# A change to a kernel

A Trainium2 kernel in raw Bass. Each change is traced through the code before it is run; then its result is given, and at the end why.

## The inputs

From the reference program:

~~~python
D_MODEL = 1024
BATCH = 1
SEQ = 256
DEPTH = 2
CHUNK = 64
Q_BLOCK = 128
HEAD_DIM = 64
D_MIX = D_MODEL
A_HEADS = 6
A_LEFT_CHUNKS = 8
A_REL_MAX = 128
A_NUM_REL = CHUNK + A_REL_MAX
B_HEADS = 5
IDX_HEADS = 8
IDX_DIM = 32
TOPK_MAX = 256
C_HEADS = 5
C_Q_RANK = 384
C_KV_RANK = 256
C_NOPE = 64
C_ROPE = 32
C_V = 64
D_FF = 2816
ROPE_THETA = 10000.0
EPS = 1e-6
NEG = -1e30
A_W = A_HEADS * HEAD_DIM
B_W = B_HEADS * HEAD_DIM
C_W = C_HEADS * C_V
IN_SIZES = (A_W, A_W, A_W, B_W, B_W, B_W, IDX_HEADS * IDX_DIM, IDX_DIM, IDX_HEADS,
            C_Q_RANK, C_KV_RANK, C_ROPE)
D_IN = 3 * A_W + 3 * B_W + IDX_HEADS * IDX_DIM + IDX_DIM + IDX_HEADS + C_Q_RANK + C_KV_RANK + C_ROPE
DEPTH_2 = 1
CTX_LEN = 256
GRID_W = 64
ML_WIDTH = D_MODEL // 2
ML_HEADS = 4
ML_HEAD_DIM = ML_WIDTH // ML_HEADS
ML_CHUNK = 128
GLA_WIDTH = D_MODEL - ML_WIDTH
GLA_HEADS = 4
GLA_DV = GLA_WIDTH // GLA_HEADS
GLA_KEY_WIDTH = GLA_WIDTH // 2
GLA_DK = GLA_KEY_WIDTH // GLA_HEADS
GLA_RANK = 16
def setup_inputs(seed=0):
    out = dict(first_inputs(seed))
    for name, value in second_inputs(seed + 1).items():
        if name != "x":
            out[name + "_2"] = value
    return out
def setup_inputs(seed=0):
    import zlib
    import numpy as np
    out = dict(_drawn_inputs(seed))
    spreads = {}
    factors = {'a_rel_bias': 3.405,
     'c_q_norm': 8.0,
     'c_kv_norm': 6.835,
     'ffn2_norm': 3.423,
     'b_mod_2': 2.813,
     'norm1_g_2': 7.836,
     'ml_norm_g_2': 64.0,
     'gla_alpha_b_2': 7.131,
     'gla_norm_g_2': 21.65,
     'norm2_g_2': 52.08,
     'norm_f_g_2': 8.463,
     'ml_conv_w_2': 6.406}
    for name, (base, spread) in spreads.items():
        noise = np.random.default_rng([zlib.crc32(name.encode()), seed]).standard_normal(out[name].shape)
        drawn = base * np.exp(spread * noise) if base else spread * noise
        out[name] = jnp.asarray(drawn.astype(out[name].dtype))
    for name, factor in factors.items():
        out[name] = (out[name] * factor).astype(out[name].dtype)
    return out
~~~

## The kernel

This version passes the check below. Parts that the changes do not touch are left out, as marked.

~~~python
import numpy as np
import concourse.bass as bass
from concourse import mybir
from contextlib import ExitStack
F32 = mybir.dt.float32
U32 = mybir.dt.uint32
F32R = mybir.dt.float32r
ALU = mybir.AluOpType
ACT = mybir.ActivationFunctionType
AX = mybir.AxisListType
NEG = -1e30
LOW = -3e38
# ... lines 13 to 15 left out
        self.sem, self.n, self.k = sem, 0, 0
    def up(self):
        self.n += 1
        return self.sem, 1
    def last(self):
        return self.sem, self.n
    def next(self):
        self.k += 1
        return self.sem, self.k
# ... lines 25 to 27 left out
    def up(self):
        self.n += 16
        return self.sem, 16
    def next(self):
        self.k += 16
        return self.sem, self.k
# ... lines 34 to 41 left out
        self.base, self.at, self.end = base, at, end
# ... lines 43 to 49 left out
        self.n, self.src, self.shape, self.slot, self.split = n, src, shape, slot, split
        self.stage, self.freed, self.after = stage, freed, after
def build(nc, A, out):
    ctx = ExitStack()
    with ctx:
# ... lines 55 to 60 left out
        PB = [ctx.enter_context(nc.psum_tensor(f"PB{i}", [128, 512], F32)) for i in range(8)]
        NS, SLOT, BIGN = 5, 2240, 18460
        with (nc.sbuf_tensor("RAW", [128, NS * SLOT], F32) as RAW, nc.sbuf_tensor("HTF", [128, 8192], F32) as HTF,
# ... lines 64 to 66 left out
        HTR = sb("HTR", 128, 8192, dt=F32R)
# ... lines 68 to 71 left out
        X = sb("X", 128, 2, 1024)
        CST = sb("CST", 128, 768)
        IDENT, J, J8 = CST[:, 0:128], CST[:, 128:256], CST[:, 256:384]
# ... lines 75 to 78 left out
        SM = sb("SM", 128, 256)
# ... lines 80 to 84 left out
        v_step, s_step = sig("v_step"), sig("s_step")
# ... lines 86 to 99 left out
        def plan(src, shape, freed, after, split=True, stage=None, slots=NS):
# ... lines 101 to 134 left out
        def plan_out(w, base, slots=NS):
# ... lines 136 to 169 left out
        FFN, HYB = [None] * 4, [None] * 2
        for l in range(2):
            FFN[2 * l] = plan_ffn(2 * l)
            HYB[l] = plan_hybrid(l)
            FFN[2 * l + 1] = plan_ffn(2 * l + 1)
        SECOND = plan_second()
        FAR_HIGH, FAR_LOW = [], []
        first_of = {i: FFN[i]["gate"][0].n for i in range(4)}
# ... lines 178 to 184 stand in the diff
            while hi < min(t.n + 2 + ahead, len(TILES)) and loaded(hi):
                hi += 1
            while lo < min(t.n + 1 + ahead, hi):
                lo += 1
            assert lo > t.n
            FAR_HIGH.append(hi)
            FAR_LOW.append(lo)
        made = {"high": 0, "low": 0}
        def highs(e, t):
            while made["high"] < FAR_HIGH[t.n]:
                u = TILES[made["high"]]
                made["high"] += 1
                if u.split:
                    e.wait_ge(slot_in[u.slot].sem, 16 * u.visit)
                    e.activation(u.h, u.raw, ACT.Copy).then_inc(*high_done.up())
# ... lines 200 to 208 left out
        def mm3(e, o, ls, rs):
            for k, ((lh, ll), (rh, rl)) in enumerate(zip(ls, rs)):
                e.matmul(o, lh, rh, start=k == 0, stop=False)
                e.matmul(o, lh, rl, start=False, stop=False)
                last = e.matmul(o, ll, rh, start=False, stop=k == len(ls) - 1)
            return last
# ... lines 215 to 231 left out
        def setup_sync(e):
            e.dma_start(X[:, :, :], A["x"].rearrange("o (b p) n -> p (o b) n", p=128)).then_inc(*x_in.up())
# ... lines 234 to 249 left out
        def setup_tensor(e):
            e.wait_ge(cst_in.sem, N_CST)
            e.transpose(PB[0][:, 0:nrow], ROWS[0:nrow, :], IDENT[0:nrow, 0:nrow])
            e.transpose(PB[1][:, 0:64], ROWS2[0:64, :], IDENT[0:64, 0:64]).then_inc(*rows_turned.up())
# ... lines 254 to 271 left out
        SQ, RSTD = SM[:, 64:68], SM[:, 68:70]
# ... lines 273 to 276 left out
        def sqrt_ready(e):
            e.wait_ge(*sqrt_tried.last())
            e.activation(SM[0:1, 70:71], ONES[0:1, 0:1], ACT.Sqrt).then_inc(*sqrt_tried.up())
        def squares_scalar(e, pieces, ready, x_before, hn):
            sqrt_ready(e)
            for b, lo, hi, n in pieces:
                e.wait_ge(ready.sem, x_before + n)
                e.activation(hn[:, b, lo:hi], X[:, b, lo:hi], ACT.Square, scale=1.0 / 32,
                             accum_out=SQ[:, 2 * b + (lo > 0):2 * b + (lo > 0) + 1]).then_inc(*sq_done.up())
        def sqrt_scalar(e, dst):
            e.wait_ge(*ms_done.next())
            e.activation(dst, dst, ACT.Sqrt).then_inc(*rs_done.up())
        counted = {"sq": 0}
        def rstd_vector(e, pieces):
# ... lines 291 to 295 left out
            e.reciprocal(RSTD, RSTD).then_inc(*ms_done.up())
        def rstd_of(e, views, n, dst, junk):
# ... lines 298 to 302 left out
            e.tensor_scalar(dst, dst, 1.0 / n, EPS, ALU.mult, ALU.add).then_inc(*v_step.up())
            e.wait_ge(*v_step.last())
            e.reciprocal(dst, dst).then_inc(*ms_done.up())
        def normed_vector(e, pieces, hn):
            rstd_vector(e, pieces)
            e.wait_ge(*rs_done.next())
            for j in range(4):
                q = slice(j * 256, (j + 1) * 256)
                e.tensor_scalar(hn[:, 1, q], X[:, 1, q], RSTD[:, 1:2], None, ALU.mult).then_inc(*hn_v.up())
        def normed_scalar(e, pieces, ready, x_before, hn):
# ... lines 313 to 315 left out
            for j in range(4):
                q = slice(j * 256, (j + 1) * 256)
                e.activation(hn[:, 0, q], X[:, 0, q], ACT.Copy, scale=RSTD[:, 0:1]).then_inc(*hn_s.up())
# ... lines 319 to 335 left out
        def turn_scalar(e, gain, banks):
            turn_count["s"] += 1
            for kc in range(8):
                e.wait_ge(turned.sem, 8 * (turn_count["s"] - 1) + kc + 1)
                hd, _, ps = turned_views(kc, banks)
                e.activation(hd, ps, ACT.Copy, scale=1.0 if gain is None else gain(kc)).then_inc(*ht_high.up())
        def turn_vector(e, gain, banks):
            turn_count["v"] += 1
            for kc in range(8):
                e.wait_ge(*ht_high.next())
                hd, ld, ps = turned_views(kc, banks)
# ... lines 347 to 367 left out
        def mm3_arriving(e, groups):
            turn_count["p"] += 1
            ends = []
            for k in range(8):
                e.wait_ge(ht_low.sem, 8 * (turn_count["p"] - 1) + k + 1)
                for o, ls, rs in groups:
                    (lh, ll), (rh, rl) = ls[k], rs[k]
                    e.matmul(o, lh, rh, start=k == 0, stop=False)
                    e.matmul(o, lh, rl, start=False, stop=False)
                    last = e.matmul(o, ll, rh, start=False, stop=k == 7)
                    if k == 7:
                        ends.append(last)
            return ends
        def turned_halves(s):
            return [(HTH[:, k, s], HTL[:, k, s]) for k in range(8)]
# ... lines 383 to 403 left out
        def ffn_tensor(e, i):
            base = 22 * i
# ... lines 406 to 423 left out
            for f in range(22):
# ... lines 425 to 435 left out
                for x, (w, done) in enumerate(((wg, gate_done), (wu, up_done))):
# ... lines 437 to 440 left out
                    mm3(e, bank[:, x * 256:(x + 1) * 256], weight_halves(w, q), HT).then_inc(*done.up())
# ... lines 442 to 461 left out
        def ffn_vector(e, i, pieces):
            l, which = i // 2, i % 2 + 1
            base = 22 * i
# ... lines 465 to 479 left out
            for f in range(22):
# ... lines 481 to 487 left out
                if f >= 3:
                    e.wait_ge(down_done.sem, base + f - 2)
# ... lines 490 to 528 left out
            for b in range(2):
                for h in range(2):
                    e.wait_ge(*(down_done.at(base + 22) if b and h else group_done.next()))
                    xv = X[:, b, h * 512:(h + 1) * 512]
                    e.scalar_tensor_tensor(xv, PB[2 * b + h][:, :], 0.5, xv, ALU.mult, ALU.add).then_inc(*x_done.up())
        def ffn_scalar(e, i, pieces, ready, x_before):
            l, which = i // 2, i % 2 + 1
            base = 22 * i
# ... lines 537 to 544 left out
            for f in range(22):
# ... lines 546 to 549 left out
                e.wait_ge(up_done.sem, base + f + 1)
                if f >= 3:
                    e.wait_ge(prod_done.sem, base + f - 2)
# ... lines 553 to 559 left out
        win_read = sig("win_read")
# ... lines 561 to 564 left out
        dots_done, scored = sig("dots_done"), sig("scored")
        b_roped, selected, p_step = sig("b_roped"), sig("selected"), sig("p_step")
        heads_turned, heads_read = sig("heads_turned"), sig("heads_read")
        att_scored, att_shift, att_exp = sig("att_scored"), sig("att_shift"), sig("att_exp")
        att_turned, att_copied = sig("att_turned"), sig("att_copied")
        att_summed, att_out = sig("att_summed"), sig("att_out")
        ot_turned, ot_high, ot_low = sig("ot_turned"), sig("ot_high"), sig("ot_low")
        bias_in, bias_masked = arrival("bias_in"), sig("bias_masked")
        c = Region(BIG, 0, BIGN)
        H, O, WB = c(2, 3080), c(2, 1024), c(6, 256)
        H_HN = O
        LTH, LTL = Region(BIGR, c.at, BIGN)(5, 256), Region(BIGR, c.at + 1280, BIGN)(5, 256)
        lt = Region(BIG, c.at, c.at + 2560)
        SCR, WRK, SEL, TMP = lt(2, 256), lt(2, 256), lt(2, 256), lt(2, 256)
# ... lines 579 to 585 stand in the diff
        tmp = Region(BIG, 6160, 6160 + 2048)
        RT, IK = (tmp(640), tmp(640)), tmp(2, 4, 32)
        RT_LATE = (H[:, 0, 2408:3048], H[:, 1, 2408:3048])
        WI = SM[:, 16:32].rearrange("p (b h) -> p b h", b=2)
        M8 = SM[:, 32:48].rearrange("p (b m) -> p b m", b=2)
        FREE = HTF[:, :].rearrange("p (i n) -> p i n", n=512)[:, :, 256:512]
        FREED = HTF[:, :].rearrange("p (i n) -> p i n", n=512)[:, :, 0:256]
        FREEDR = HTR[:, :].rearrange("p (i n) -> p i n", n=512)[:, :, 0:256]
# ... lines 594 to 602 stand in the diff
            S1 = ROPE[:, b, off + d:off + d + h].unsqueeze(1).broadcast_to([128, nh, h])
            S2 = ROPE[:, b, off + d + h:off + 2 * d].unsqueeze(1).broadcast_to([128, nh, h])
            t1 = rt[0][:, 0:nh * d].rearrange("p (n d) -> p n d", d=d)
# ... lines 606 to 612 left out
        HEADS = []
        for dst, base, w, sc in ((AQ, 0, 384, 0.125), (AK, 384, 384, 1.0), (CQ, 0, 0, float(96 ** -0.5)), (CK, 0, 0, 1.0),
                                 (BQ, 1152, 320, 0.125), (BK, 1472, 320, 1.0)):
            if w:
                for k0, k1 in ((0, 2), (2, 3)):
                    m = min(128, w - k0 * 128)
                    HEADS.append((dst[0:m, k0:k1, :], [H[:, b, base + k * 128:base + k * 128 + m]
                                                       for k in range(k0, k1) for b in range(2)], sc))
            else:
                src = QC if dst is CQ else KC
# ... lines 623 to 674 stand in the diff
                    p, b = a
                    w, n = t["in"][p], 2 * p + b
# ... lines 677 to 690 stand in the diff
                    for k in range(5):
                        for b in range(2):
                            last = e.transpose(PB[4 + k // 2][:, (k % 2) * 256 + b * 128:(k % 2) * 256 + (b + 1) * 128],
                                               LN[:, b, k * 128:(k + 1) * 128], IDENT)
                    last.then_inc(*latent_turned.up())
                elif what == "index_turn":
# ... lines 697 to 725 left out
                elif what == "dots":
# ... lines 727 to 731 left out
                    else:
                        e.wait_ge(scored.sem, 2 * l + 1)
                    for h in range(8):
                        r = slice(32 * (h % 4), 32 * (h % 4) + 32)
                        last = e.matmul(dot_place(b, h), IQT[r, h // 4, b * 128:(b + 1) * 128], IKT[r, 0:128 * (b + 1)],
                                        start=True, stop=True)
                    last.then_inc(*dots_done.up())
                elif what == "heads":
                    if a[0] == 0:
                        e.wait_ge(win_read.sem, 22 * l + 14)
# ... lines 742 to 803 stand in the diff
                    m, b, h = a
                    w, s, q = t["out"][m // 2], slice(b * 128, (b + 1) * 128), slice(h * 512, (h + 1) * 512)
                    if (b, h) == (0, 0):
                        e.wait_ge(ot_low.sem, 8 * l + m + 1)
                        if m % 2 == 0:
                            tile_ready(e, w)
                        if m == 0:
                            e.wait_ge(win_read.sem, 22 * l + 22)
                            e.wait_ge(heads_read.sem, 14 * l + 14)
                    o = PB[2 * b + h][:, :]
                    e.matmul(o, OTH[:, m % 4, s], w.h[:, OUT_ROW[m], q], start=m == 0, stop=False)
                    e.matmul(o, OTH[:, m % 4, s], w.l[:, OUT_ROW[m], q], start=False, stop=False)
                    last = e.matmul(o, OTL[:, m % 4, s], w.h[:, OUT_ROW[m], q], start=False, stop=m == 7)
                    if (b, h) == (1, 1):
# ... lines 818 to 823 stand in the diff
            n = 0
            for j in range(4):
                w = tiles[j]
                tile_ready(e, w)
                if j == 0:
                    for x in mm3_arriving(e, [(PB[4 + b][:, 0:256], turned_halves(slice(b * 128, (b + 1) * 128)),
                                               weight_halves(w, slice(0, 256))) for b in range(2)]):
# ... lines 831 to 840 left out
        def project_out_vector(e, tiles, gate):
            for j in range(4):
                lows(e, tiles[j])
                for b in range(2):
                    bank = PB[4 + (2 * j + b) % 4][:, 0:256]
                    xv = X[:, b, j * 256:(j + 1) * 256]
# ... lines 847 to 849 left out
                    e.tensor_tensor(xv, xv, bank, ALU.add).then_inc(*x_done.up())
        def project_out_scalar(e, tiles):
            for j in range(4):
# ... lines 853 to 859 stand in the diff
            junk = LN.rearrange("p b n -> p (b n)")
            gains = [col("c_q_norm", l * 3 + k) if k < 3 else col("c_kv_norm", l * 2 + k - 3) for k in range(5)]
            def index_scores(b):
                nk = 128 * (b + 1)
                if b == 1:
                    e.wait_ge(win_read.sem, 22 * l + 6)
# ... lines 866 to 868 left out
                dst = SCR[:, b, 0:nk]
                e.wait_ge(*dots_done.next())
                e.tensor_scalar(dst, dot_place(b, 0), 0.0, WI[:, b, 0:1], ALU.max, ALU.mult).then_inc(*v_step.up())
                e.tensor_scalar(TMP[:, 1, 0:nk], dot_place(b, 1), 0.0, WI[:, b, 1:2], ALU.max, ALU.mult).then_inc(*v_step.up())
                weighted = v_step.last()
                for h in range(1, 8):
# ... lines 875 to 880 left out
                    e.tensor_tensor(dst, dst, TMP[:, h % 2, 0:nk], ALU.add).then_inc(*v_step.up())
                    weighted = following
                e.wait_ge(*v_step.last())
                e.memset(SCR[0:64, b, nk - 64:nk], NEG).then_inc(*scored.up())
            def selection(r_):
                src_ = SCR if r_ == 0 else WRK
                if r_ == 0:
                    e.wait_ge(*scored.last())
                for b in range(2):
                    nk = 128 * (b + 1)
                    if r_:
                        e.wait_ge(*replaced[b])
                    e.max(M8[:, b, :], src_[:, b, 0:nk]).then_inc(*v_step.up())
                maxed = v_step.n
                for b in range(2):
                    nk = 128 * (b + 1)
                    e.wait_ge(v_step.sem, maxed - 1 + b)
                    e.match_replace(WRK[:, b, 0:nk], M8[:, b, :], src_[:, b, 0:nk], LOW).then_inc(*v_step.up())
                    replaced[b] = v_step.last()
                if r_ == 7:
                    e.wait_ge(*v_step.last())
                    for b in range(2):
                        nk = 128 * (b + 1)
                        x = e.tensor_scalar(SEL[:, b, 0:nk], WRK[:, b, 0:nk], -2e38, NEG, ALU.is_gt, ALU.mult)
                    x.then_inc(*selected.up())
            replaced = [None, None]
            for what, *a in ORDER:
                if what == "prod":
# ... lines 909 to 911 left out
                    if a == [3, 0]:
                        e.wait_ge(win_read.sem, 22 * l + 6)
# ... lines 914 to 922 left out
                elif what == "latent_turn":
                    e.wait_ge(*latent_turned.next())
                    for k in range(5):
                        ps = PB[4 + k // 2][:, (k % 2) * 256:(k % 2) * 256 + 256]
# ... lines 927 to 929 left out
                    for k in range(5):
                        ps = PB[4 + k // 2][:, (k % 2) * 256:(k % 2) * 256 + 256]
# ... lines 932 to 934 left out
                elif what == "index_turn":
                    lows(e, t["uq"])
                    e.wait_ge(index_turned.sem, 2 * l + 2)
                    e.tensor_copy(IKT, PB[4][:, 0:256]).then_inc(*ik_done.up())
                elif what == "uq":
                    lows(e, t["ukv"])
                    for b in range(2):
                        e.wait_ge(*wq_done.next())
                        e.tensor_copy(QC[:, b, :], PB[2 + b][:, 0:480]).then_inc(*qc_done.up())
                elif what == "dots":
# ... lines 945 to 972 stand in the diff
            for b in range(2):
                for h in range(2):
                    e.wait_ge(*(chunk_done.at(8 * l + 8) if b and h else group_done.next()))
                    xv = X[:, b, h * 512:(h + 1) * 512]
# ... lines 977 to 990 stand in the diff
                    if a == [3, 1]:
                        sqrt_scalar(e, SM[:, 0:2])
# ... lines 993 to 999 stand in the diff
                    e.wait_ge(index_turned.sem, 2 * l + 1)
                    e.activation(IQT.rearrange("p k n -> p (k n)"), PB[7][:, 0:512], ACT.Copy).then_inc(*iq_done.up())
                elif what == "uq":
                    highs(e, t["ukv"])
                elif what == "ukv":
                    for b in range(2):
                        for h in range(2):
                            e.wait_ge(*wkv_done.next())
                            e.activation(KV[:, b, h * 320:(h + 1) * 320], PB[5 + h][:, 0:320], ACT.Copy).then_inc(*kv_done.up())
                elif what == "heads":
                    for g in range(*a):
                        dst, srcs, sc = HEADS[g]
                        e.wait_ge(heads_turned.sem, 14 * l + g + 1)
                        if g == 10:
                            e.wait_ge(win_done.sem, 22 * l + 22)
# ... lines 1015 to 1040 stand in the diff
            e.wait_ge(bias_in.sem, 16 * (l + 1))
            e.memset(WB[64:128, :, 192:256], NEG).then_inc(*bias_masked.up())
            e.wait_ge(*bias_masked.last())
            e.wait_ge(win_read.sem, 22 * l + 8)
            for b in range(2):
                rope(e, H[:, b, 2112:2400].rearrange("p (n d) -> p n d", d=32), 9, 32, b, 128, RT).then_inc(*p_step.up())
                rope(e, H[:, b, 3048:3080].rearrange("p (n d) -> p n d", d=32), 1, 32, b, 128, RT).then_inc(*p_step.up())
# ... lines 1048 to 1059 left out
            e.wait_ge(win_read.sem, 22 * l + 22)
# ... lines 1061 to 1073 left out
        QR, KR = Region(BIG, AT_A, AT_A + 3072)(4, 256), Region(BIG, AT_A + 1024, AT_A + 3072)(4, 512)
        D64, W2 = Region(BIG, AT_A, AT_A + 512)(512), Region(BIG, AT_A + 512, AT_A + 1024)(512, parts=32)
        QT, KT, KTOK = reg(4, 256), reg(4, 512), reg(4, 512)
# ... lines 1077 to 1084 left out
        USES, USE = [], {}
        def use(name, dst, width, engine=None, parts=128, scale=1.0, heads=False):
# ... lines 1087 to 1134 left out
        def evacuate(e, me, *names):
            for name in names:
                _, engine, dst, src, scale, _ = USES[USE[name]]
                if engine == me:
# ... lines 1139 to 1142 left out
                    elif me == "V":
                        e.tensor_scalar(dst, src, scale, None, ALU.mult).then_inc(*bank_read_v.up())
                    else:
                        e.activation(dst, src, ACT.Copy, scale=scale).then_inc(*bank_read_s.up())
# ... lines 1147 to 1224 left out
        def mixer_vector(e):
# ... lines 1226 to 1240 left out
            def convolved(x, h):
                src, dst, h0, nt = ((QR, QT, 0, 256), (KR, KT, 4, 512))[x]
# ... lines 1243 to 1393 left out
        late = Region(HTF, 5000, 6128)
# ... lines 1395 to 1398 left out
        CP, NAT = tmp(4, 5, 8), tmp(4, 5, 8)
# ... lines 1400 to 1487 left out
        CS = [tmp(4, 129), tmp(4, 129)]
# ... lines 1489 to 1491 left out
        HM = tmp(2, 4, 128)
# ... lines 1493 to 1534 left out
        def mlstm_vector(e):
            e.wait_ge(*nat_done.last())
            n_state = n_out = 0
            for kind, d, c in STEPS:
                b = ORD[d][c]
                if kind == "state":
# ... lines 1541 to 1543 left out
                    for p in range(2):
                        e.wait_ge(*state_full.next())
                        for h in range(2):
                            hh = 2 * p + h
                            src, dst = PB[p][:, h * 129:(h + 1) * 129], CS[d][:, hh, :]
# ... lines 1549 to 1579 left out
                for hh in range(4):
                    dst = HM[:, b, hh, :]
# ... lines 1582 to 1586 left out
        def mlstm_scalar(e):
            for n_out, (kind, d, c) in enumerate(s for s in STEPS if s[0] == "out"):
# ... lines 1589 to 1592 left out
                for h in range(4):
                    x = e.activation(EE[:, h, :], PB[2][:, h * 128:(h + 1) * 128], ACT.Exp,
                                     bias=NAT[:, b, 0, 4 * d + h:4 * d + h + 1])
# ... lines 1596 to 1902 left out
        def peer_vector(e):
# ... lines 1904 to 1932 left out
            def selection(b, h, n):
                i = h % 2
                wk = WK[i].rearrange("p a b -> p (a b)")
                if n < 10:
                    x = n // 5
                    return top16(i, n % 5, TS[i][:, x, :], TI[i][:, x, :], SC[:, h, b, x, :], wk[:, 0:128])
                if n == 10:
                    return e.tensor_copy(TIF[i], TI[i].bitcast(U32))
                if n == 11:
                    return e.tensor_tensor(CD[i], TS[i][:, 0, :].unsqueeze(2).broadcast_to([128, 16, 16]),
                                           TS[i][:, 1, :].unsqueeze(1).broadcast_to([128, 16, 16]), ALU.add)
                if n < 17:
                    return top16(i, n - 12, BS[:, b, h, :], BI[i], CD[i].rearrange("p a b -> p (a b)"), wk)
                if n == 27:
                    return e.scalar_tensor_tensor(IDX[:, b, h * 16:(h + 1) * 16], ID1[i], 128.0, ID2[i], ALU.mult, ALU.add)
                x, n = (n - 17) // 5, (n - 17) % 5
                if n == 0:
                    return e.tensor_scalar(I1[i].bitcast(U32), BI[i].bitcast(U32), (4, 15)[x], None,
                                           (ALU.logical_shift_right, ALU.bitwise_and)[x])
                if n == 1:
                    return e.tensor_copy(I1F[i], I1[i].bitcast(U32))
                if n == 2:
                    return e.tensor_tensor(OH[i], I1F[i].unsqueeze(2).broadcast_to([128, 16, 16]),
                                           IO16.unsqueeze(1).broadcast_to([128, 16, 16]), ALU.is_equal)
                if n == 3:
                    return e.tensor_tensor(OH[i], OH[i], TIF[i][:, x, :].unsqueeze(1).broadcast_to([128, 16, 16]),
                                           ALU.mult)
                return e.tensor_reduce((ID1, ID2)[x][i], OH[i], AX.X, ALU.add)
            def piece():
# ... lines 1962 to 2059 left out
        def peer_scalar(e):
# ... lines 2061 to 2066 left out
            def score(j):
# ... lines 2068 to 2283 left out
~~~

## The check

Each version is built for the chip and then run in the instruction-level simulator with its race detector on. The run must end, and the outputs must be finite and agree with the reference within bounds. A version can fail by a data race, a semaphore race, a deadlock, NaN or inf, wrong values, a read of memory that it has not written, or a refusal by the build. The simulator fills memory that was never written with NaN and refuses most reads of bytes that still belong to an earlier tile.

## Change 1, to the kernel above

~~~diff
--- before.py
+++ after.py
@@ -178,7 +178,7 @@
         hi = lo = 0
         for t in TILES:
             ffn_tile = any(t in g for f in FFN for g in (f["gate"], f["up"], f["down"], list(f["mod"].values())))
-            ahead = 2 if ffn_tile else 1
+            ahead = 2 if ffn_tile or any(t is h["out"][3] for h in HYB) else 1
             def loaded(u):
                 return all((w.before is None or w.before.after <= t.n) and
                            (w.stage is None or first_of[w.stage] <= t.n) for w in TILES[:u + 1])
@@ -579,7 +579,8 @@
         c.at += 2560
         LN = c(2, 640)
         QC, KV, KC = c(2, 480), c(2, 640), c(2, 480)
-        IQT, IKT = c(2, 256), c(256)
+        INDEX = c(768)
+        IQT, IKT = INDEX[:, 0:512].rearrange("p (k n) -> p k n", k=2), INDEX[:, 512:768]
         QCV = QC.rearrange("p b (h d) -> p b h d", d=96)
         KVV = KV.rearrange("p b (h d) -> p b h d", d=128)
         KCV = KC.rearrange("p b (h d) -> p b h d", d=96)
@@ -594,9 +595,10 @@
         AQ, AK, CQ, CK = FREE[:, 0:3, :], FREE[:, 3:6, :], FREE[:, 6:11, :], FREE[:, 11:16, :]
         BQ, BK = FREED[:, 0:3, :], FREED[:, 3:6, :]
         OTH, OTL = FREEDR[:, 6:10, :], FREEDR[:, 10:14, :]
-        P_EXP = LN.rearrange("p b n -> p (b n)")[:, 0:768].rearrange("p (a n) -> p a n", a=3)
-        P_T = LN.rearrange("p b n -> p (b n)")[:, 768:1280].rearrange("p (a n) -> p a n", a=2)
-        ROWSTAT = SM[:, 48:64]
+        P_EXP = LN.rearrange("p b n -> p (b n)")[:, 0:768].rearrange("p (a n) -> p a n", a=2)
+        P_T = INDEX.rearrange("p (a n) -> p a n", a=2)
+        SHIFT, EXPSUM, RECIP = (SM[:, x:x + 2 * n].rearrange("p (a b) -> p a b", b=2)
+                                for x, n in ((48, 2), (52, 4), (60, 2)))
         def rope(e, x, nh, d, b, off, rt):
             h = d // 2
             C = ROPE[:, b, off:off + d].unsqueeze(1).broadcast_to([128, nh, d])
@@ -623,52 +625,52 @@
                 for h0, h1 in ((0, 2), (2, 4), (4, 5)):
                     HEADS.append((dst[0:96, h0:h1, :], [src[:, b, h * 96:(h + 1) * 96]
                                                         for h in range(h0, h1) for b in range(2)], sc))
-        HEAD_BANKS = (5, 6, 4, 7, 2, 3, 7, 2, 3, 7, 0, 1, 2, 3)
-        UNITS = []
+        HEAD_BANKS = (5, 6, 5, 6, 2, 3, 2, 3, 2, 3, 0, 1, 2, 3)
+        PAIRS = []
         for h in range(6):
-            for b in range(2):
-                nk, r = 128 * (b + 1), slice(64 * (h % 2), 64 * (h % 2) + 64)
-                UNITS.append((AQ[r, h // 2, b * 128:(b + 1) * 128], AK[r, h // 2, 0:nk], (J, WB[:, h, 128 * (1 - b):256]),
-                              [H[:, kb, 768 + h * 64:768 + (h + 1) * 64] for kb in range(b + 1)],
-                              O[:, b, h * 64:(h + 1) * 64], False))
+            r = slice(64 * (h % 2), 64 * (h % 2) + 64)
+            PAIRS.append((AQ[r, h // 2, :], AK[r, h // 2, :], [(J, WB[:, h, 128 * (1 - b):256]) for b in range(2)],
+                          [H[:, b, 768 + h * 64:768 + (h + 1) * 64] for b in range(2)], O[:, :, h * 64:(h + 1) * 64], False))
         for h in (1, 2, 3, 4, 0):
-            for b in range(2):
-                nk = 128 * (b + 1)
-                UNITS.append((CQ[0:98, h, b * 128:(b + 1) * 128], CK[0:98, h, 0:nk], None,
-                              [KVV[:, kb, h, 64:128] for kb in range(b + 1)],
-                              O[:, b, 704 + h * 64:704 + (h + 1) * 64], False))
+            PAIRS.append((CQ[0:98, h, :], CK[0:98, h, :], None, [KVV[:, b, h, 64:128] for b in range(2)],
+                          O[:, :, 704 + h * 64:704 + (h + 1) * 64], False))
         for h in (4, 0, 1, 2, 3):
-            for b in range(2):
-                nk, r = 128 * (b + 1), slice(64 * (h % 2), 64 * (h % 2) + 64)
-                UNITS.append((BQ[r, h // 2, b * 128:(b + 1) * 128], BK[r, h // 2, 0:nk], (IDENT, SEL[:, b, 0:nk]),
-                              [H[:, kb, 1792 + h * 64:1792 + (h + 1) * 64] for kb in range(b + 1)],
-                              O[:, b, 384 + h * 64:384 + (h + 1) * 64], True))
-        NU = len(UNITS)
+            r = slice(64 * (h % 2), 64 * (h % 2) + 64)
+            PAIRS.append((BQ[r, h // 2, :], BK[r, h // 2, :], [(IDENT, SEL[:, b, 0:128 * (b + 1)]) for b in range(2)],
+                          [H[:, b, 1792 + h * 64:1792 + (h + 1) * 64] for b in range(2)],
+                          O[:, :, 384 + h * 64:384 + (h + 1) * 64], True))
+        NP = len(PAIRS)
+        PART = (slice(0, 128), slice(128, 384))
+        def score_bank(i):
+            return PB[5 - i % 2]
+        def turned_bank(i):
+            return PB[6 + i % 2]
         OUT_CHUNKS, OUT_ROW = (0, 1, 2, 6, 7, 5, 3, 4), (0, 1, 0, 1, 1, 0, 0, 1)
         ORDER = [("prod", p, b) for p in range(4) for b in range(2)]
-        ORDER += [("prod", 4, 0), ("latent_turn",), ("prod", 4, 1), ("index_turn",), ("prod", 5, 0), ("prod", 5, 1), ("uq",),
-                  ("prod", 6, 0), ("prod", 6, 1), ("ukv",), ("prod", 7, 0), ("dots", 1), ("prod", 7, 1), ("prod", 8, 0),
-                  ("dots", 0), ("prod", 8, 1), ("heads", 0, 4), ("prod", 9, 0)]
-        FILL = {1: ("prod", 9, 1), 2: ("heads", 4, 7), 3: ("prod", 10, 0), 4: ("heads", 7, 10), 5: ("prod", 10, 1),
-                11: ("heads", 10, 14)}
-        n_turned, pieces_ = 0, []
-        for i in range(NU + 2):
-            ORDER.append(("sum", i))
-            if i in FILL:
-                ORDER.append(FILL[i])
-            ready, pieces_ = pieces_[:2], pieces_[2:]
-            if n_turned < 8 and i >= max(12 + n_turned, 4 * n_turned + 6):
-                ORDER.append(("turn", n_turned))
-                pieces_ += [("piece", n_turned, b, h) for b in range(2) for h in range(2)]
-                n_turned += 1
-            ORDER += ready
-            ORDER.append(("score", i))
-        ORDER += pieces_
-        for m in range(n_turned, 8):
-            ORDER += [("turn", m)] + [("piece", m, b, h) for b in range(2) for h in range(2)]
+        ORDER += [("prod", 4, 0), ("latent_turn",), ("prod", 4, 1), ("prod", 5, 0), ("index_turn",), ("prod", 5, 1), ("uq",),
+                  ("prod", 6, 0), ("prod", 6, 1), ("ukv",), ("prod", 7, 0), ("dots", 1), ("prod", 7, 1), ("heads", 0, 2),
+                  ("prod", 8, 0), ("heads", 2, 4), ("dots", 0), ("prod", 8, 1), ("score", 0)]
+        FILL = {0: [("prod", 9, 0)], 1: [("prod", 9, 1)], 2: [("prod", 10, 0)], 3: [("prod", 10, 1)], 4: [("heads", 4, 7)],
+                5: [("heads", 7, 10)], 6: [("heads", 10, 14)]}
+        TURN_AT = {2 * m + 3: m for m in range(8)}
+        pieces_ = []
+        for i in range(NP + 1):
+            if i + 1 < NP:
+                ORDER.append(("score", i + 1))
+            ready = pieces_[:3 if i < NP else 4] if i > 6 else []
+            pieces_ = pieces_[len(ready):]
+            if i in TURN_AT:
+                ORDER.append(("turn", TURN_AT[i], i))
+                pieces_ += [("piece", TURN_AT[i], b, h) for b in range(2) for h in range(2)]
+            if i > 0:
+                ORDER.append(("sum", i - 1))
+            ORDER += FILL.get(i, []) + ready
+            if i < NP:
+                ORDER.append(("probs", i))
+        ORDER += [("turn", 7, NP + 1)] + pieces_ + [("piece", 7, b, h) for b in range(2) for h in range(2)]
         def hybrid_tensor(e, l):
             t = HYB[l]
-            base = NU * l
+            base = NP * l
             turn_tensor(e, X, TURN_IN, X_AFTER[f"hyb{l}"] - 8)
             for what, *a in ORDER:
                 if what == "prod":
@@ -677,14 +679,15 @@
                     if p == 0:
                         if b == 0:
                             tile_ready(e, w)
-                            for x in mm3_arriving(e, [(PB[y][:, 0:280], turned_halves(slice(y * 128, (y + 1) * 128)),
+                            for x in mm3_arriving(e, [(prod_bank(y), turned_halves(slice(y * 128, (y + 1) * 128)),
                                                        weight_halves(w, slice(0, 280))) for y in range(2)]):
                                 x.then_inc(*win_done.up())
                         continue
                     if b == 0:
                         tile_ready(e, w)
-                    e.wait_ge(win_read.sem, 22 * l + n - 1)
-                    mm3(e, PB[n % 2][:, 0:280], turned_halves(slice(b * 128, (b + 1) * 128)),
+                    if n > 3:
+                        e.wait_ge(win_read.sem, 22 * l + n - (3 if n < 8 else 1))
+                    mm3(e, prod_bank(n), turned_halves(slice(b * 128, (b + 1) * 128)),
                         weight_halves(w, slice(0, 280))).then_inc(*win_done.up())
                 elif what == "latent_turn":
                     e.wait_ge(*latent_normed.next())
@@ -742,62 +745,67 @@
                         e.wait_ge(kv_done.sem, 4 * l + 4)
                     elif a[0] == 4:
                         e.wait_ge(*kc_done.next())
-                        e.wait_ge(heads_read.sem, 14 * l + 4)
-                    elif a[0] == 7:
-                        e.wait_ge(heads_read.sem, 14 * l + 7)
-                    else:
+                        e.wait_ge(scored.sem, 2 * l + 2)
+                    elif a[0] == 10:
                         e.wait_ge(*b_roped.next())
-                        e.wait_ge(heads_read.sem, 14 * l + 10)
                     for g in range(*a):
-                        if g == 2:
-                            e.wait_ge(scored.sem, 2 * l + 2)
+                        if HEAD_BANKS[g] in HEAD_BANKS[:g]:
+                            before = max(y for y in range(g) if HEAD_BANKS[y] == HEAD_BANKS[g])
+                            e.wait_ge(heads_read.sem, 14 * l + before + 1)
                         for x, src in enumerate(HEADS[g][1]):
                             m = src.shape[1]
                             last = e.transpose(PB[HEAD_BANKS[g]][0:m, x * 128:(x + 1) * 128], src, IDENT)
                         last.then_inc(*heads_turned.up())
+                elif what == "score":
+                    i = a[0]
+                    q, k, added, vs, dst, late = PAIRS[i]
+                    if i == 0:
+                        e.wait_ge(heads_read.sem, 14 * l + 4)
+                        e.wait_ge(*bias_masked.next())
+                    if i == 1:
+                        e.wait_ge(scored.sem, 2 * l + 2)
+                    if i == 6:
+                        e.wait_ge(heads_read.sem, 14 * l + 10)
+                    if late:
+                        e.wait_ge(heads_read.sem, 14 * l + 14)
+                        e.wait_ge(selected.sem, l + 1)
+                    if i - 2 in TURN_AT:
+                        e.wait_ge(ot_low.sem, 8 * l + TURN_AT[i - 2] + 1)
+                    for b in range(2):
+                        o = score_bank(i)[:, PART[b]]
+                        last = e.matmul(o, q[:, b * 128:(b + 1) * 128], k[:, 0:128 * (b + 1)], start=True, stop=added is None)
+                        if added is not None:
+                            last = e.matmul(o, *added[b], start=False, stop=True)
+                    last.then_inc(*att_scored.up())
+                elif what == "probs":
+                    i = a[0]
+                    e.wait_ge(att_exp.sem, base + i + 1)
+                    if i == 0:
+                        e.wait_ge(heads_read.sem, 14 * l + 4)
+                    elif i == 1:
+                        e.wait_ge(scored.sem, 2 * l + 2)
+                    else:
+                        e.wait_ge(att_out.sem, base + i - 1)
+                    for x in range(3):
+                        last = e.transpose(turned_bank(i)[:, x * 128:(x + 1) * 128], P_EXP[:, i % 2, x * 128:(x + 1) * 128],
+                                           IDENT)
+                    last.then_inc(*att_turned.up())
                 elif what == "sum":
-                    u = a[0] - 2
-                    if u < 0:
-                        continue
-                    e.wait_ge(att_copied.sem, base + u + 1)
-                    vs = UNITS[u][3]
-                    for kb, v in enumerate(vs):
-                        last = e.matmul(PB[4 + u % 3][:, 0:64], P_T[:, u % 2, kb * 128:(kb + 1) * 128], v,
-                                        start=kb == 0, stop=kb == len(vs) - 1)
-                    last.then_inc(*att_summed.up())
-                elif what == "score":
-                    u = a[0] - 1
-                    if 0 <= u < NU:
-                        e.wait_ge(att_exp.sem, base + u + 1)
-                        for kb in range(UNITS[u][1].shape[-1] // 128):
-                            last = e.transpose(PB[4 + u % 3][:, 256 + kb * 128:256 + (kb + 1) * 128],
-                                               P_EXP[:, u % 3, kb * 128:(kb + 1) * 128], IDENT)
-                        last.then_inc(*att_turned.up())
-                    u = a[0]
-                    if u < NU:
-                        q, k, added, vs, dst, late = UNITS[u]
-                        ps = PB[4 + u % 3][:, 0:k.shape[-1]]
-                        if u == 0:
-                            e.wait_ge(heads_read.sem, 14 * l + 4)
-                            e.wait_ge(win_read.sem, 22 * l + 18)
-                            e.wait_ge(*bias_masked.next())
-                        if u == 12:
-                            e.wait_ge(heads_read.sem, 14 * l + 10)
-                        if u >= 3:
-                            e.wait_ge(att_out.sem, base + u - 2)
-                        if late:
-                            e.wait_ge(heads_read.sem, 14 * l + 14)
-                            e.wait_ge(selected.sem, l + 1)
-                        last = e.matmul(ps, q, k, start=True, stop=added is None)
-                        if added is not None:
-                            last = e.matmul(ps, added[0], added[1], start=False, stop=True)
-                        last.then_inc(*att_scored.up())
+                    i = a[0]
+                    if i == 0:
+                        e.wait_ge(win_read.sem, 22 * l + 18)
+                    e.wait_ge(att_copied.sem, base + i + 1)
+                    v = PAIRS[i][3]
+                    e.matmul(turned_bank(i)[:, 384:448], P_T[:, i % 2, 0:128], v[0], start=True, stop=True)
+                    e.matmul(turned_bank(i)[:, 448:512], P_T[:, i % 2, 128:256], v[0], start=True, stop=False)
+                    e.matmul(turned_bank(i)[:, 448:512], P_T[:, i % 2, 256:384], v[1], start=False,
+                             stop=True).then_inc(*att_summed.up())
                 elif what == "turn":
-                    m = a[0]
-                    e.wait_ge(att_out.sem, base + 4 * m + 4)
-                    e.wait_ge(ot_low.sem, 8 * l + m)
+                    m, i = a
+                    e.wait_ge(att_out.sem, base + 2 * m + 2)
+                    e.wait_ge(att_exp.sem, base + min(i + 1, NP))
                     for b in range(2):
-                        last = e.transpose(PB[7][:, b * 128:(b + 1) * 128],
+                        last = e.transpose(score_bank(i)[:, b * 128:(b + 1) * 128],
                                            O[:, b, OUT_CHUNKS[m] * 128:(OUT_CHUNKS[m] + 1) * 128], IDENT)
                     last.then_inc(*ot_turned.up())
                 else:
@@ -818,6 +826,8 @@
                         last.then_inc(*chunk_done.up())
                     elif m == 7:
                         last.then_inc(*group_done.up())
+        def prod_bank(n):
+            return PB[n % (4 if n < 8 else 2)][:, 0:280]
         def dot_place(b, h):
             return PB[(2, 3, 4, 7)[h % 4]][:, (h // 4) * 256:(h // 4) * 256 + 128 * (b + 1)]
         def project_out_tensor(e, tiles, x_before):
@@ -853,7 +863,7 @@
                 highs(e, tiles[j])
         def hybrid_vector(e, l):
             t = HYB[l]
-            base = NU * l
+            base = NP * l
             turn_vector(e, lambda kc: col("mix_norm", l * 8 + kc), TURN_IN)
             rstd_vector(e, PIECES_FFN)
             e.wait_ge(*rs_done.next())
@@ -945,28 +955,28 @@
                     if a[0] == 1:
                         e.wait_ge(wkv_done.sem, 4 * l + 4)
                     index_scores(a[0])
+                elif what == "score":
+                    i = a[0]
+                    e.wait_ge(*att_scored.next())
+                    for b in range(2):
+                        x = e.tensor_reduce(SHIFT[:, i % 2, b:b + 1], score_bank(i)[:, PART[b]], AX.X, ALU.max, negate=True)
+                    x.then_inc(*att_shift.up())
+                elif what == "probs":
+                    if a[0] < 8:
+                        selection(a[0])
                 elif what == "sum":
-                    u = a[0] - 2
-                    if u >= 0:
-                        m = ROWSTAT[:, (u % 4) * 4:(u % 4) * 4 + 4]
-                        e.wait_ge(att_exp.sem, base + u + 1)
-                        e.reciprocal(m[:, 3:4], m[:, 2:3]).then_inc(*v_step.up())
-                        e.wait_ge(*v_step.last())
-                        e.wait_ge(*att_summed.next())
-                        e.tensor_scalar(UNITS[u][4], PB[4 + u % 3][:, 0:64], m[:, 3:4], None, ALU.mult).then_inc(*att_out.up())
-                elif what == "score":
-                    u = a[0]
-                    if u < NU:
-                        m = ROWSTAT[:, (u % 4) * 4:(u % 4) * 4 + 4]
-                        e.wait_ge(*att_scored.next())
-                        e.tensor_reduce(m[:, 0:1], PB[4 + u % 3][:, 0:UNITS[u][1].shape[-1]], AX.X, ALU.max,
-                                        negate=True).then_inc(*att_shift.up())
-                    if u < 8:
-                        selection(u)
+                    i = a[0]
+                    e.wait_ge(att_exp.sem, base + i + 1)
+                    e.reciprocal(RECIP[:, i % 2, :], EXPSUM[:, i % 4, :]).then_inc(*v_step.up())
+                    e.wait_ge(*v_step.last())
+                    e.wait_ge(*att_summed.next())
+                    e.tensor_tensor(PAIRS[i][4], turned_bank(i)[:, 384:512].rearrange("p (b n) -> p b n", b=2),
+                                    RECIP[:, i % 2, :].unsqueeze(2).broadcast_to([128, 2, 64]),
+                                    ALU.mult).then_inc(*att_out.up())
                 elif what == "turn":
-                    m = a[0]
+                    m, i = a
                     e.wait_ge(*ot_high.next())
-                    e.tensor_tensor(OTL[:, m % 4, :], PB[7][:, 0:256], OTH[:, m % 4, :].bitcast(F32),
+                    e.tensor_tensor(OTL[:, m % 4, :], score_bank(i)[:, 0:256], OTH[:, m % 4, :].bitcast(F32),
                                     ALU.subtract).then_inc(*ot_low.up())
                     if m % 2 == 0:
                         lows(e, t["out"][m // 2])
@@ -977,14 +987,15 @@
                     e.tensor_tensor(xv, xv, PB[2 * b + h][:, :], ALU.add).then_inc(*x_done.up())
         def hybrid_scalar(e, l):
             t = HYB[l]
-            base = NU * l
+            base = NP * l
             turn_scalar(e, lambda kc: col("mix_norm", l * 8 + kc), TURN_IN)
+            highs(e, t["in"][0])
             squares_scalar(e, PIECES_FFN, x_done, X_AFTER[f"hyb{l}"] - 8, H_HN)
             sqrt_scalar(e, RSTD)
             for what, *a in ORDER:
                 if what == "prod":
                     p, b = a
-                    if b == 0:
+                    if b == 0 and p > 0:
                         highs(e, t["in"][p])
                     if a == [0, 0]:
                         e.wait_ge(*rs_done.last())
@@ -993,7 +1004,7 @@
                         sqrt_scalar(e, SM[:, 2:4])
                     n, j = 2 * p + b, HYB_IN[p]
                     e.wait_ge(win_done.sem, 22 * l + n + 1)
-                    e.activation(H[:, b, j * 280:(j + 1) * 280], PB[n % 2][:, 0:280], ACT.Copy,
+                    e.activation(H[:, b, j * 280:(j + 1) * 280], prod_bank(n), ACT.Copy,
                                  scale=RSTD[:, b:b + 1]).then_inc(*win_read.up())
                 elif what == "index_turn":
                     highs(e, t["uq"])
@@ -1015,26 +1026,24 @@
                         src = PB[HEAD_BANKS[g]][0:dst.shape[0], 0:dst.shape[1] * 256].rearrange("p (k n) -> p k n", n=256)
                         e.activation(dst, src, ACT.Copy, scale=sc).then_inc(*heads_read.up())
                 elif what == "score":
-                    u = a[0] - 1
-                    if 0 <= u < NU:
-                        nk = UNITS[u][1].shape[-1]
-                        e.wait_ge(att_turned.sem, base + u + 1)
-                        if u >= 2:
-                            e.wait_ge(att_summed.sem, base + u - 1)
-                        e.activation(P_T[:, u % 2, 0:nk], PB[4 + u % 3][:, 256:256 + nk], ACT.Copy).then_inc(*att_copied.up())
-                    u = a[0]
-                    if u < NU:
-                        nk = UNITS[u][1].shape[-1]
-                        m = ROWSTAT[:, (u % 4) * 4:(u % 4) * 4 + 4]
-                        e.wait_ge(*att_shift.next())
-                        e.activation(P_EXP[:, u % 3, 0:nk], PB[4 + u % 3][:, 0:nk], ACT.Exp, bias=m[:, 0:1],
-                                     accum_out=m[:, 2:3]).then_inc(*att_exp.up())
+                    i = a[0]
+                    e.wait_ge(*att_shift.next())
+                    for b in range(2):
+                        x = e.activation(P_EXP[:, i % 2, PART[b]], score_bank(i)[:, PART[b]], ACT.Exp,
+                                         bias=SHIFT[:, i % 2, b:b + 1], accum_out=EXPSUM[:, i % 4, b:b + 1])
+                    x.then_inc(*att_exp.up())
+                elif what == "probs":
+                    i = a[0]
+                    e.wait_ge(att_turned.sem, base + i + 1)
+                    if i >= 2:
+                        e.wait_ge(att_summed.sem, base + i - 1)
+                    e.activation(P_T[:, i % 2, :], turned_bank(i)[:, 0:384], ACT.Copy).then_inc(*att_copied.up())
                 elif what == "turn":
-                    m = a[0]
+                    m, i = a
                     e.wait_ge(*ot_turned.next())
                     if m >= 4:
                         e.wait_ge(chunk_done.sem, 8 * l + m - 3)
-                    e.activation(OTH[:, m % 4, :], PB[7][:, 0:256], ACT.Copy).then_inc(*ot_high.up())
+                    e.activation(OTH[:, m % 4, :], score_bank(i)[:, 0:256], ACT.Copy).then_inc(*ot_high.up())
                     if m % 2 == 0:
                         highs(e, t["out"][m // 2])
         def hybrid_gpsimd(e, l):
~~~

### Trace

1. Hunks in order.
- `FAR_HIGH`/`FAR_LOW`: look-ahead 2 for `h["out"][3]`.
- `INDEX = c(768)` holds `IQT`, `IKT`.
- `P_EXP` becomes 2x384 in `LN`; `P_T` becomes 2x384 in `INDEX`; `SM[:, 48:64]` is split into `SHIFT`, `EXPSUM`, `RECIP`.
- `HEAD_BANKS` changes; 32 units become 16 `PAIRS`; score banks are PB5/PB4, turned banks PB6/PB7; `ORDER`, `FILL`, `TURN_AT` are new.
- Tensor: `prod_bank`, head waits, `score`, `probs`, `sum`, `turn`.
- Vector: reduces, `selection` under `probs`, a broadcast multiply, `turn` from the score bank.
- Scalar: `highs` of `in[0]` earlier, exps, copies, `turn`.

2. Space. Old `IQT` 2*256 plus `IKT` 256 is 768 floats, equal to `INDEX`. The statistics take 48:52, 52:60, 60:64, the old sixteen columns. Nothing grows.

3. Does `P_T` overwrite index operands still being read? Its first write waits `att_turned` for pair 0. The transposes behind that count follow both `dots` groups on TensorE, where the Trainium skill's tensor-engine page says matmuls complete in program order. Closed. `LN` is read by the `latent_turn` transposes, also earlier on that queue.

4. Products. n=4 uses bank 0 and waits `win_read` 1, the read of n=0; n=7 waits 4, the read of n=3. n=8 waits 7, covering bank 0's n=4. n=21 waits 20, covering n=19 in bank 1. Closed.

5. Score bank. Pair i writes PB[5 - i%2], columns 0:128 and 128:384, inside 512. The second `start=True` clears bits after the first group has ended, and data stay. Pair i follows `probs(i-2)`, which waited `att_exp` base+i-1, so the exp of i-2 has read the bank and `SHIFT[:, i%2]`. `P_EXP` slot i%2 was transposed before scalar passed `probs(i-2)`. `P_T` waits `att_summed` base+i-1. `EXPSUM` has four slots, and reciprocal i-4 completed before reduce i. Closed.

6. Turned bank. `probs(i)` waits `att_out` base+i-1, releasing the sum of i-2. Columns 384:448 form one group; 448:512 form a later two-matmul group. `att_copied` precedes both. The multiply has one PSUM input and one SBUF broadcast, legal for VectorE.

7. Score 0 (PB5) waits `heads_read` 4 and score 1 (PB4) waits both `scored` counts. Heads 2 and 3 reuse PB5/6 after counts 1 and 2. Heads 4 to 9 rotate PB2/3 with computed waits.

8. `ORDER` by hand, middle trips:
- i=2: score 3, sum 1, prod (10,0), probs 2.
- i=3: score 4, turn (0,3), sum 2, prod (10,1), probs 3.
- i=4: score 5, sum 3, heads 4..6, probs 4.
- i=5: score 6, turn (1,5), sum 4, heads 7..9, probs 5.
- i=6: score 7, sum 5, heads 10..13, probs 6.
Turn 0 now stands before the last input product. Previously the first turn stood at i=12, with the last product at i=5.

9. Does turn 0 write memory that prod (10,1) still reads? Scalar writes `OTH[:, m % 4, :]`, row 6 of `FREEDR`, which is columns 0:256 of the 512-wide rows of `HTR`. Vector writes `OTL[:, 0, :]`, row 10. Prod (10,1) reads `turned_halves`, i.e. `HTH[:, k, s]` and `HTL[:, k, s]` for k=0..7. The definitions of `HTH` and `HTL` are left out. The printed lines still locate the dependence. `BQ` occupies rows 0:3 of the same `FREED`, and scalar waits `win_done.sem, 22 * l + 22` at `g == 10` before writing it. `AQ` and `AK` in `FREE` are written during products without that wait. So `FREED` is the storage released by product 22, which fits eight high plus eight low rows of 256 tokens: rows 6 and 10 are then `HTH` k=6 and `HTL` k=2.

10. Is any wait between them? Before writing `OTH`, scalar waits only `ot_turned` (m=0 skips `chunk_done`). TensorE's transposes for that count precede prod (10,1). After them TensorE needs `att_copied` 3, already posted by scalar's probs 2, and `win_read` 20, posted before turn 0. No `ot_high` or `ot_low` wait precedes the product, and scalar does not wait `win_done` 22. Write and read are unordered both ways; `OTL` on vector has the same gap. The product's many matmuls run right when scalar copies PB4. This is a data race on both layers.

11. Score 6 at i=5: TensorE waits `heads_read.sem, 14 * l + 10`. By then groups 0..3 and 4..6 were transposed, so the count can reach only 14l+7. Groups 7..9 are in `FILL` 5, behind score 6 on the same engine. Scalar increments only after `heads_turned`. TensorE therefore stops for ever, on layer 0, if execution gets that far. This is a certain deadlock, two trips after step 10.

12. Remaining turns. Odd i always gives PB4. Score i+2 waits the matching `ot_low`. Pieces drain 3 per trip from i=7; trip 13 has two left, trip 15 one, and trip 16 takes all four of chunk 6. Piece (6,0,0) waits `ot_low` 8l+7 before turn 7 reuses PB4. `att_out` base+2m+2 matches `OUT_CHUNKS`: chunk 6 needs pairs 6 and 7 at m=3; chunk 5 needs pairs 10 and 11 at m=5. Closed.

13. Tile look-ahead. At turn 6 the farthest tile is `out[3]`+3. With five rotating slots it follows `out[1]`, whose last piece (3,1,1) is in trip 12. The slot planner is left out, so this rests on that rotation. Early `highs` of `in[0]` now precedes squares and `sqrt_scalar`; no printed line makes its loads depend on those.

14. Weighing. Two faults stand: the unordered `OTH`/`OTL` writes against prod (10,1) in trip 3, and the TensorE self-wait at score 6 in trip 5. The deadlock follows wholly from printed lines; the race relies on the inferred placement of `HTH`/`HTL`, strongly fixed by the `win_done` wait. The race is met earlier in execution, before anything stalls, so a detector reporting at the access stops there. A report made only from the stalled run would name the deadlock. The forecast is a data race first, with deadlock as the alternative.

Verdict before the run: it fails with a data race (chance of passing: 2 in 100).

### Result

The version failed with a data race.

~~~text
RaceCondition: Single-core race (core 0)
READ(HTR) without proper synchronization with prior op WRITE(HTR) which is Activation instruction #149, but this READ is only synchronized with Activation instructions through #146.
Prior Instruction I-16903 : ACT Activation wait:S[ot_turned]>=1 out=[dt.float32r@HTR_set+3072:[[8192, 128], [1, 256]]] in=[dt.float32@PB4_set:[[512, 128], [1, 256]], 0, 1, 0] func=ActivationFunctionType.Copy  update:S[ot_high]++1
Current Instruction I-2755 :  PE Matmult out=[dt.float32@PB1_set:[[512, 128], [1, 280]]] in=[dt.float32r@HIGH_set+3920:[[11200, 128], [1, 280]], dt.float32r@HTR_set+3200:[[8192, 128], [1, 128]]] start_tensor_calc=False stop_tensor_calc=False tile_size=(128, 128) tile_position=(0, 0) 
~~~

## Trying a fix

Steps 9 and 10 found this: #149 writes OTH row 6 at HTR+3072, and product (10,1) reads HTR+3200. Step 11's deadlock must go too. Moving (10,1) into trip 2 and both C head groups before score 6 mends both in `FILL`, keeping every turn.

~~~diff
--- before.py
+++ after.py
@@ -651,6 +651,6 @@
                   ("prod", 6, 0), ("prod", 6, 1), ("ukv",), ("prod", 7, 0), ("dots", 1), ("prod", 7, 1), ("heads", 0, 2),
                   ("prod", 8, 0), ("heads", 2, 4), ("dots", 0), ("prod", 8, 1), ("score", 0)]
-        FILL = {0: [("prod", 9, 0)], 1: [("prod", 9, 1)], 2: [("prod", 10, 0)], 3: [("prod", 10, 1)], 4: [("heads", 4, 7)],
-                5: [("heads", 7, 10)], 6: [("heads", 10, 14)]}
+        FILL = {0: [("prod", 9, 0)], 1: [("prod", 9, 1)], 2: [("prod", 10, 0), ("prod", 10, 1)], 3: [("heads", 4, 7)],
+                4: [("heads", 7, 10)], 6: [("heads", 10, 14)]}
         TURN_AT = {2 * m + 3: m for m in range(8)}
         pieces_ = []
~~~

Turn 0's `ot_turned` now follows the last product on TensorE, so `OTH` and then `OTL` are written after its reads. Groups 7 to 9 are turned in trip 4, before score 6 waits for count 10. Product 21 waits `win_read` 20, which scalar reaches without it. Remaining risk lies in code past trip 3 that the failed run never reached: piece order, bank reuse at later turns, tile look-ahead and the left-out slot planner. Those counts close by hand. Chance of passing: 80 in 100.

The patched version passed the check.

The run confirms that the schedule of `FILL` clears the reported race and that the deadlock does not appear; the patched version was not run on a chip. The patch cures the race and keeps turn 0 in trip 3. It gives up the last product's place between scores 4 and 5. Moving heads 4 to 6 to trip 3 was not needed: trip 4 also precedes score 6. No run tested either move alone.

## Why change 1 failed

The rule, from the code and the message: the first write into reused storage must be ordered after its last reader; where the reader runs on another engine, the writer must wait, directly or through earlier waits, for something raised after that read. Before the change the order of TensorE supplied this, because the first turn followed the last product. The Trainium skill's tensor-engine page says that matmuls complete in program order, so `ot_turned` then covered the product.

The second rule: an engine must not wait for a count that depends on work it issues only later. Before the change groups 7 to 9 stood ahead of the first C score.

A chip would be harmed too: the skill's architecture page calls unsynchronised access to the same memory a real hazard, and the self-wait would hang it (not run).

The trace in hindsight. Step 10 decided it, built on step 9's arithmetic, and holds.

Step 9 inferred the places of `HTH` and `HTL` from the `g == 10` wait, their definitions being left out. The message settles the high half. The low half, `OTL` in row 10, stays inferred. Step 13 rested on the unprinted slot planner; the passing run supports it only for the simulator.

Step 11's deadlock recounts correctly from the printed lines. The failing run stopped before it, and the patched version lacks it, because groups 7 to 9 come in trip 4.

To carry over. When a schedule change moves the first write into reused storage, find the last reader in every engine's order and check that, for a reader on another engine, a wait of the writer, direct or through other engines, covers something raised after that read; then recheck each wait against increments that its own engine makes possible only later.
